# A change to a kernel

A Trainium2 kernel in raw Bass. Each change is traced through the code before it is run; then its result is given, and at the end why.

## The inputs

From the reference program:

~~~python
D_MODEL = 1024
BATCH = 1
SEQ = 512
DEPTH = 1
DEC_BATCH = 1
DEC_SEQ = 1024
PAST_LEN = 128
N_MEM = 256
GRID_W = 64
HEAD_DIM = 64
D_MIX = D_MODEL
D_SGU = D_MIX // 2
SGU_HEADS = D_SGU // HEAD_DIM
D_NA = D_MIX - D_SGU
NA_HEADS = D_NA // HEAD_DIM
D_IN = 2 * D_SGU + 3 * D_NA
CHUNK = 128
NA_KH_MAX = 8
NA_KW = 16
NA_QCOLS = 16
NA_KCOLS = 2 * NA_KW
N_COL_BLOCKS = GRID_W // NA_QCOLS
XA_HEADS = 4
XA_HEAD_DIM = 128
D_XA = XA_HEADS * XA_HEAD_DIM
N_GROUPS = 4
EXPERTS_PER_GROUP = 8
N_EXPERTS = N_GROUPS * EXPERTS_PER_GROUP
TOP_K_IN_GROUP = 2
D_EXPERT = 128
EPS = 1e-6
kernel_name = 'hymba_gmlp_natten_hmoe_encoder'
_drawn_inputs = setup_inputs
def setup_inputs(seed: int = 0) -> dict:
    key = jax.random.key(seed)
    ks = jax.random.split(key, 32)
    nrm = lambda k, shape, s: jax.random.normal(k, shape, jnp.float32) * s
    gain = lambda k, shape: 1.0 + 0.02 * jax.random.normal(k, shape, jnp.float32)
    L = DEPTH
    return {
        'x_prompt': nrm(ks[0], (BATCH, SEQ, D_MODEL), 1.0),
        'x_sample': nrm(ks[1], (DEC_BATCH, DEC_SEQ, D_MODEL), 1.0),
        'mem_prompt': nrm(ks[2], (BATCH, N_MEM, D_MODEL), 1.0),
        'mem_sample': nrm(ks[3], (DEC_BATCH, N_MEM, D_MODEL), 1.0),
        'g_mix': gain(ks[4], (L, D_MODEL)),
        'w_in': nrm(ks[5], (L, D_MODEL, D_IN), D_MODEL ** -0.5),
        'g_sgu_v': gain(ks[6], (L, D_SGU)),
        'sgu_w': nrm(ks[7], (L, SGU_HEADS, CHUNK, CHUNK), CHUNK ** -0.5),
        'sgu_b': 1.0 + nrm(ks[8], (L, SGU_HEADS, CHUNK), 0.02),
        'na_rpb': nrm(ks[9], (L, NA_HEADS, 2 * NA_KH_MAX - 1, 2 * NA_KW - 1), 0.1),
        'g_out_a': gain(ks[10], (L, D_SGU)),
        'g_out_b': gain(ks[11], (L, D_NA)),
        'w_out': nrm(ks[12], (L, D_MIX, D_MODEL), D_MIX ** -0.5),
        'g_xattn': gain(ks[13], (L, D_MODEL)),
        'g_mem': gain(ks[14], (L, D_MODEL)),
        'w_xq': nrm(ks[15], (L, D_MODEL, D_XA), D_MODEL ** -0.5),
        'w_xkv': nrm(ks[16], (L, D_MODEL, 2 * D_XA), D_MODEL ** -0.5),
        'w_xo': nrm(ks[17], (L, D_XA, D_MODEL), D_XA ** -0.5),
        'g_moe': gain(ks[18], (L, D_MODEL)),
        'w_router_group': nrm(ks[19], (L, D_MODEL, N_GROUPS), D_MODEL ** -0.5),
        'w_router_expert': nrm(ks[20], (L, D_MODEL, N_EXPERTS), D_MODEL ** -0.5),
        'w_exp_gate': nrm(ks[21], (L, N_EXPERTS, D_MODEL, D_EXPERT), D_MODEL ** -0.5),
        'w_exp_up': nrm(ks[22], (L, N_EXPERTS, D_MODEL, D_EXPERT), D_MODEL ** -0.5),
        'w_exp_down': nrm(ks[23], (L, N_EXPERTS, D_EXPERT, D_MODEL), D_EXPERT ** -0.5),
        'g_final': gain(ks[24], (D_MODEL,)),
    }
def setup_inputs(seed=0):
    import zlib
    import numpy as np
    out = dict(_drawn_inputs(seed))
    spreads = {}
    factors = {'g_sgu_v': 3.302,
     'sgu_b': 3.382,
     'g_out_a': 2.897,
     'g_out_b': 2.825,
     'g_xattn': 8.0,
     'g_mem': 5.429,
     'g_final': 8.114,
     'g_moe': 8.0}
    for name, (base, spread) in spreads.items():
        noise = np.random.default_rng([zlib.crc32(name.encode()), seed]).standard_normal(out[name].shape)
        drawn = base * np.exp(spread * noise) if base else spread * noise
        out[name] = __import__('jax').numpy.asarray(drawn.astype(out[name].dtype))
    for name, factor in factors.items():
        out[name] = (out[name] * factor).astype(out[name].dtype)
    return out
~~~

## The kernel

This version passes the check below. Parts that the changes do not touch are left out, as marked.

~~~python
import concourse.bass as bass
from concourse import mybir
from contextlib import ExitStack
F32 = mybir.dt.float32
F32R = mybir.dt.float32r
I32 = mybir.dt.int32
ALU = mybir.AluOpType
ACT = mybir.ActivationFunctionType
AX = mybir.AxisListType.X
P = 128
D = 1024
KT = D // P
SEQ_P, SEQ_S = 512, 1024
T = SEQ_P + SEQ_S
NT = T // P
CH = 512
NCH = T // CH
N_MEM = 256
HALF = 512
NH = 8
HD = 64
NPAIR = NH // 2
GW = 64
KC = 32
QC = 16
QROWS = 4
GTOK = QROWS * GW
NKG = T // GTOK
KREL = 12
XH = 4
NG, EPG = 4, 8
NE = NG * EPG
FE = 128
EPS = 1e-6
MASKED = -1.0e30
NA_SCALE = HD ** -0.5
XA_SCALE = P ** -0.5
NA_GROUPS = [((0, 1), 4, False), ((0, 1), 0, False),
             ((2, 3), 4, False), ((2, 3, 4), 0, True), ((3, 4, 5), 0, True), ((4, 5), 0, False)]
COL_START = [0, 8, 24, 32]
NOVER = (2 * T + NE * (P - 1)) // P - NE
NOVER += 4 - NOVER % 4
NBLK = NE + NOVER
TG = 4
RING = 6
W_RING = 10
OVER_SLOTS = (2, 6, 8, 9, 0, 1)
AHEAD = 6
EARLY = 4
# ... lines 50 to 56 stand in the diff
    with ctx:
        def sem(name):
            return ctx.enter_context(nc.semaphore(name))
        def pair(name):
            return [sem(f"{name}_{j}") for j in range(2)]
        used = [0]
        def at(kb, *shape, dt=F32):
            used[0] += 1
            base = nc.sbuf_base + (-nc.sbuf_base) % 32
            return nc.alloc_sbuf_tensor_at(f"at_{kb}_{used[0]}".replace(".", "_"), [P, *shape], dt, offset=base + int(kb * 1024))[:]
        bank = [ctx.enter_context(nc.psum_tensor(f"bank{i}", [P, 512], F32)) for i in range(8)]
        def dram(name, shape, dt=F32):
            return nc.dram_tensor(name, shape, dt, kind="Internal").ap()
        y_mix = dram("y_mix", [T, 2 * HALF])
        v_att = dram("v_att", [T, HALF])
        rpb_pad = dram("rpb_pad", [NH * 15, 96])
        xn_moe = dram("xn_moe", [T, D])
        y_tok = dram("y_tok", [N_EARLY + 2 * T, D])
        h_kept = dram("h_kept", [T, D])
        xT_hi_all, xT_lo_all = dram("xT_hi_all", [P, KT, T]), dram("xT_lo_all", [P, KT, T])
        ident = at(192, P)
        small = at(192.5, 224)
        g_mix, g_xattn, g_mem, g_out = (small[:, 8 * n:8 * n + 8] for n in range(4))
        sgu_b = small[:, 40:48]
        neg_half = small[:, 48:49]
        eps = small[:, 49:50]
        ms = small[:, 64:96]
        ms_eps = small[:, 96:128]
        rs = small[:, 128:160]
        na_st = small[:, 160:192]
        xa_st = small[:, 192:224]
        w_uvv = [at(16 * n, KT, HALF) for n in range(3)]
        x_in = [at(144 + 4 * j, D) for j in range(2)]
        w_uvv_lo = [at(16 * n, KT, HALF, dt=F32R) for n in range(3)]
        w_uvv_hi = [at(96 + 16 * n, KT, HALF, dt=F32R) for n in range(3)]
        x_hi = [at(152 + 4 * j, KT, P, dt=F32R) for j in range(2)]
        x_T = [at(160 + 4 * j, KT, P) for j in range(2)]
        x_lo = [at(160 + 4 * j, KT, P, dt=F32R) for j in range(2)]
        v_g, v_n, u_g, mixed, y_a = (at(168 + 2 * n, HALF) for n in range(5))
        y_an = [at(178 + 2 * j, HALF) for j in range(2)]
        v_st = [at(182 + 2 * j, HALF) for j in range(2)]
        sq_junk = at(186, HALF)
        x_junk0, x_junk = at(168, D), at(188, D)
        sgu_nat = at(188, NH, P)
        sgu_wT = at(194, NH, P)
        gv_row = at(198, HALF)
        na_bias = [at(kb, 2, 2, KREL, KC) for kb in (108, 96, 120, 108)]
        na_bias_row = [at(kb + 6, 2, 2, KREL, KC) for kb in (108, 96, 120, 108)]
        w_qk = [at(132 + 4 * j, KT, P) for j in range(2)]
        w_qk_hi = [at(kb, KT, P, dt=F32R) for kb in (140, 194)]
        w_qk_lo = [at(132 + 4 * j, KT, P, dt=F32R) for j in range(2)]
        xT_hi = [at(kb, KT, CH, dt=F32R) for kb in (48, 80, 16)]
        xT_lo = [at(kb, KT, CH, dt=F32R) for kb in (64, 32, 0)]
        bias_src = at(200, 3, 15, KC)
# ... lines 111 to 119 left out
        w_out_hi = [at(kb, KT, HALF, dt=F32R) for kb in (80, 168)]
# ... lines 121 to 124 left out
        y_hi = [at(kb, KT, P, dt=F32R) for kb in (202, 104)]
        y_lo = [at(116 + 4 * j, KT, P, dt=F32R) for j in range(2)]
        yb_junk = at(200, HALF)
        mem_in = [at(kb, D) for kb in (108, 112, 184, 188)]
        mem_junk = at(152, D)
        mem_T = [at(kb, KT, N_MEM) for kb in (160, 108)]
        mem_lo = [at(kb, KT, N_MEM, dt=F32R) for kb in (160, 108)]
        mem_hi = [at(kb, KT, N_MEM, dt=F32R) for kb in (152, 194)]
        w_xk, w_xv = at(128, KT, HALF), at(48, KT, HALF)
        w_xk_lo, w_xv_lo = at(128, KT, HALF, dt=F32R), at(48, KT, HALF, dt=F32R)
        w_xk_hi = [at(kb, KT, P, dt=F32R) for kb in (124, 144, 148, 72)]
# ... lines 136 to 138 left out
        hs = [at(kb, D) for kb in (104, 76, 124, 72)]
        w_xq, w_xq_lo = at(128, KT, HALF), at(128, KT, HALF, dt=F32R)
        w_xq_hi = [at(kb, KT, P, dt=F32R) for kb in (124, 144, 148, 72)]
# ... lines 142 to 144 left out
        h_T = [[at(kb, KT // 2, CH) for kb in kbs] for kbs in H_T_KB]
        h_lo = [[at(kb, KT // 2, CH, dt=F32R) for kb in kbs] for kbs in H_T_KB]
        h_hi = [at(kb, KT, CH, dt=F32R) for kb in (168, 48)]
        q_x = [at(kb, XH, CH) for kb in (152, 160, 194)]
        p_x = [at(108 + 2 * n, 2, N_MEM) for n in range(4)]
        pT_x = at(48, XH, 2, CH)
        o_hi, o_lo = at(128, XH, CH, dt=F32R), at(136, XH, CH, dt=F32R)
        gm_row = at(188, D)
        r_T = [at(144 + 4 * j, KT, P) for j in range(2)]
        w_rt = at(202, KT, NG + NE)
        logit = at(203.25, NT, NG + NE)
        gate = at(205, 2, NT)
        rank_of, first_of = at(205.25, 2, NT), at(205.375, 2, NT)
        slot_src = at(205.5, NBLK, dt=I32)
        slot_dst = at(206.5, NBLK, dt=I32)
        second = at(206.75, NBLK)
        over_e = at(205.75, NOVER, dt=I32)
        over_n = at(206.25, 1, dt=I32)
        chosen_e = at(152, NT, NE)
        so_far = at(153.5, NT + 1, NE)
        one = [at(kb, 2, TG, NE) for kb in (155.25, 164.25)]
        sel = at(156.25, TG, NE)
        one_rank = at(156.75, 2, TG, NE)
        in_place = [at(158 + 2 * k, TG, P, dt=F32R) for k in range(2)]
        in_block = at(162, 2, TG, NE, dt=F32R)
        rs8 = [at(163 + 0.125 * n, TG, EPG) for n in range(8)]
        rs1 = [at(164 + 0.03125 * n, TG) for n in range(8)]
        gates = [at(187.75 + 0.0625 * n, NT) for n in range(4)]
        r11 = at(168, NE, NT - 1)
        r23 = at(170, NOVER, NE)
        over_one, over_at_one = at(168, NT, NE), at(169.5, NT, NE)
        over_e_sums = [at(173 + 0.125 * n, NE) for n in range(4)]
        over_f = at(173.5, NOVER)
        rank_i, place_i = (at(kb, 2, NT, dt=I32) for kb in (174, 174.125))
        over_small = [at(174.25 + 0.125 * n, 2, NT) for n in range(5)]
        over_place = [at(188 + 2 * n, TG, P, dt=F32R) for n in range(2)]
        over_block = [at(175 + 0.5 * n, TG, NOVER, dt=F32R) for n in range(2)]
        iota_e = at(193.375, NE)
        iota_b = at(193.5, NOVER)
        iota_j = at(193.625, NT - 1)
        first_g = at(193.6875, NG)
        first_e = at(193.75, EPG)
        token = at(193.8125, 2, 2 * NT)[:, :, 0:NT]
        before = at(184.25, P)
        ones = at(184.75, P)
        iota_p = at(187, P)
        iota_blk = at(187.5, NBLK)
        slots_kb = [48, 60, 108, 0, 12, 24, 84, 36, 72, 96]
        w_gu = [at(kb, 2, KT, FE) for kb in slots_kb]
        w_gu_lo = [at(kb, 2, KT, FE, dt=F32R) for kb in slots_kb]
        w_dn = [at(kb + 8, D) for kb in slots_kb]
        w_gu_hi = [at(kb, 2, KT, FE, dt=F32R) for kb in (194, 160)]
        x_g = [at(120 + 4 * j, D) for j in range(RING)]
        x_gT = [at(144 + 4 * j, KT, P) for j in range(2)]
        x_gT_hi = [at(144 + 4 * j, KT, P, dt=F32R) for j in range(2)]
        x_gT_lo = [at(152 + 4 * j, KT, P, dt=F32R) for j in range(2)]
        y_st = [at(176 + 4 * j, D) for j in range(2)]
        silu_g = [at(184 + 0.5 * j, FE) for j in range(2)]
        e_out = [at(185 + 0.5 * j, FE) for j in range(2)]
        act_T = [at(186 + 0.5 * j, P) for j in range(2)]
# ... lines 205 to 211 stand in the diff
        w_in_here = [pair(f"w_in_here_{n}") for n in range(3)]
        g_mix_here = sem("g_mix_here")
        xT_stored, xT_here = pair("xT_stored"), [sem(f"xT_here_{n}") for n in range(NCH)]
        consts_here = sem("consts_here")
        sgu_w_gv_here = sem("sgu_w_gv_here")
        x_here = pair("x_here")
        w_qk_here = w_in_here[1]
        bias_here = sem("bias_here")
        vals_here = [sem(f"vals_here_{part}") for part in range(3)]
        v_stored, ya_stored = pair("v_stored"), pair("ya_stored")
        na_stored = pair("na_stored")
        pool_made, fill_made = (sem(n) for n in ("pool_made", "fill_made"))
        MADE_CONST, MADE_BIAS, MADE_LAST_BIAS, MADE_ROUTE = 4, 8, 9, 22
        x_sq, x_rs, xs_ready, xt_done = (pair(n) for n in ("x_sq", "x_rs", "xs_ready", "xt_done"))
        x_eps = sem("x_eps")
        xf_evac = sem("xf_evac")
        g_sgu_t, sgu_evac = sem("g_sgu_t"), sem("sgu_evac")
        v_done, u_done, v_gelu, u_gelu, v_sq, v_rs, vn_ready, mix_done, mix_bias, ya_mul, ya_sq, vya_eps, ya_rs, yan_ready = (
            sem(n) for n in ("v_done", "u_done", "v_gelu", "u_gelu", "v_sq", "v_rs", "vn_ready", "mix_done",
                             "mix_bias", "ya_mul", "ya_sq", "vya_eps", "ya_rs", "yan_ready"))
        att_done, att_copied = sem("att_done"), sem("att_copied")
        chunk2_done, qk_done, qk_evac_v, qk_evac_s = sem("chunk2_done"), pair("qk_done"), pair("qk_evac_v"), pair("qk_evac_s")
        hi_made, lo_made = sem("hi_made"), sem("lo_made")
        s_done, s_biased, p_exp, s_rcp = (sem(n) for n in ("s_done", "s_biased", "p_exp", "s_rcp"))
        pt_done, pt_evac_s, pt_evac_v, o_done, o_evac = (
            sem(n) for n in ("pt_done", "pt_evac_s", "pt_evac_v", "o_done", "o_evac"))
        w_out_here, w_kv_xo_here, w_xq_rt_here = (sem(n) for n in ("w_out_here", "w_kv_xo_here", "w_xq_rt_here"))
        rows_here, xr_here = pair("rows_here"), pair("xr_here")
        yb_ready, yt_done = pair("yb_ready"), pair("yt_done")
        yT_evac, wo_done, h_added = sem("yT_evac"), sem("wo_done"), pair("h_added")
        mem_here = sem("mem_here")
        n_sq, n_eps, n_rs, n_ready, nt_done, nt_evac = (sem(n) for n in ("n_sq", "n_eps", "n_rs", "n_ready", "nt_done", "nt_evac"))
        xn_stored = [sem(f"xn_stored_{n}") for n in range(4)]
        h_moved = sem("h_moved")
        mm_done, mm_evac = sem("mm_done"), sem("mm_evac")
        sx_done, sx_max, sx_neg, px_exp, sx_rcp, px_ready, ptx_done, ptx_evac = (
            sem(n) for n in ("sx_done", "sx_max", "sx_neg", "px_exp", "sx_rcp", "px_ready", "ptx_done", "ptx_evac"))
        route, route_exp, exp_done, chosen, count_done, slot_ready = (
            sem(n) for n in ("route", "route_exp", "exp_done", "chosen", "count_done", "slot_ready"))
        slots_done, table_ready = (
            sem(n) for n in ("slots_done", "table_ready"))
        w_e_here = [sem(f"w_e_here_{n}") for n in range(W_RING)]
        xg_here = [sem(f"xg_here_{n}") for n in range(RING)]
        xgt_done, xg_hi, xg_lo, gu_done, e_silu, e_act, act_turned, act_evac, y_done, y_evac_s, y_evac_v = (
            sem(n) for n in ("xgt_done", "xg_hi", "xg_lo", "gu_done", "e_silu", "e_act", "act_turned", "act_evac",
                             "y_done", "y_evac_s", "y_evac_v"))
        y_sent = pair("y_sent")
        f_add, f_out = sem("f_add"), sem("f_out")
        yg_here, out_sent = [*rows_here, *(sem(f"yg_here_{n}") for n in range(2, AHEAD))], sem("out_sent")
        patch_here = [*x_here, *xT_stored]
        sum_done = wo_done
        y_filled = mem_here
        def patch_count(t):
            return (16 * (NT // 2 - 1) if t % 4 < 2 else 32 * NT // 2) + 32
        def added_count(t):
            return 2 * len(BY_PE) + 2 * (BY_DVE.index(t) + 1)
        def n_final(t):
            return FINAL_ORDER.index(t)
        def with_halves(t):
            return n_final(t) + 1 + len([u for u in BY_PE if n_final(u) <= n_final(t)])
        def y_landed(eng, t):
            eng.wait_ge(yg_here[t % AHEAD], yg_count(t))
            if 0 < t < EARLY:
                eng.wait_ge(patch_here[t % 4], patch_count(t))
# ... lines 276 to 499 left out
        def _(sp):
# ... lines 501 to 665 left out
            for k in range(2):
                for row in (N_EARLY + k * T, k * EARLY * P):
                    sp.dma_start(y_tok[row:row + EARLY * P], a["x_prompt"][0][0:EARLY * P]).then_inc(y_filled, 16)
            for t in range(2 * TPC):
                keep_rows(t)
            sp.wait_ge(mm_done, n_groups["o", NCH - 1, XH - 1] + 1)
            for e in range(3):
                load_expert(e)
            sp.wait_ge(h_moved, 16 * 2 * TPC)
            sp.wait_ge(n_ready, n_norms["moe", 2] + 1)
            load_expert(3)
            sp.wait_ge(n_ready, n_norms["moe", 5] + 1)
            load_expert(4)
            keep_rows(8)
            sp.wait_ge(h_moved, 16 * 9)
            sp.wait_ge(n_ready, n_norms["moe", 8] + 1)
            load_expert(5)
            for t in (9, 10, 11):
                keep_rows(t)
            sp.wait_ge(mm_done, n_groups["xo", NT - 1, 1] + 1)
            load_expert(6)
            sp.wait_ge(h_moved, 16 * NT)
            sp.wait_ge(n_ready, n_norms["moe", 11] + 1)
            load_expert(7)
            sp.wait_ge(mm_done, len(groups))
            for j in range(4):
                sp.wait_ge(xn_stored[j], 16 * NT // 4)
            load_expert(8)
            load_expert(9)
            for e in range(W_RING, NE):
                sp.wait_ge(gu_done, e - W_RING + 1)
                load_gate_up(e, e % W_RING)
                sp.wait_ge(y_done, e - W_RING + 1)
                load_down(e, e % W_RING)
            sp.wait_ge(table_ready, 4)
            def load_overflow(b, j, n, i, half):
                slot, _ = over_weights(n, i)
                e = sp.value_load(over_e[0:1, bass.ds(b - NE, 1)], min_val=0, max_val=NE - 1)
                sp.wait_ge(y_done, b - RING + 1)
                load_gate_up(e, slot)
                load_down(e, slot)
            overflow_blocks(sp, load_overflow)
            sp.wait_ge(y_done, 28)
            for t in range(NT):
                sp.dma_start(H[:, t], h_kept[t * P:(t + 1) * P]).then_inc(h_moved, 16)
            sp.dma_start(gf_row, a["g_final"].partition_broadcast(P)).then_inc(consts_here, 16)
            def load_y(t):
                if t >= AHEAD:
                    sp.wait_ge(yg_here[t % AHEAD], yg_count(t - AHEAD))
                for k in range(2):
                    row = N_EARLY + k * T + t * P
                    sp.dma_start(y_g[t][k], y_tok[row:row + P]).then_inc(yg_here[t % AHEAD], 16)
            for j in range(2):
                sp.wait_ge(y_sent[j], 16 * NE // 2)
            for t in range(EARLY):
                load_y(t)
            used = sp.value_load(over_n[0:1, 0:1], min_val=0, max_val=NOVER)
# ... lines 723 to 728 stand in the diff
                g, base = t // 2, 0 if t < SEQ_P // P else SEQ_P // GTOK
                y = y_prompt if t < SEQ_P // P else y_sample
                y = y[0, (g - base) * GTOK:(g - base + 1) * GTOK].rearrange("(r n c) d -> n c r d", n=4, c=QC)
                for n in range(2):
                    sp.dma_start(y[2 * (t % 2) + n], y_g[t][0][n * HD:(n + 1) * HD]).then_inc(out_sent, 16)
            sp.wait_ge(out_sent, 32 * NT)
            for j in range(4):
                sp.wait_ge(xn_stored[j], 16 * NT // 4)
        @blk.gpsimd
        def _(pool):
            xp, xsm = a["x_prompt"][0], a["x_sample"][0]
            pool.memset(neg_half, -0.5).then_inc(pool_made, 1)
            pool.memset(eps, EPS).then_inc(pool_made, 1)
            pool.memset(ident, 0.0).then_inc(pool_made, 1)
            pool.wait_ge(pool_made, 3)
            pool.affine_select(out=ident, in_=ident, compare_op=ALU.not_equal, fill=1.0, base=0,
                               pattern=[[-1, P]], channel_multiplier=1).then_inc(pool_made, 1)
            def rsqrt(col, squares, n_sq, eps_sem, n_eps, out_sem):
                pool.wait_ge(squares, n_sq)
                pool.tensor_tensor(ms_eps[:, col:col + 1], ms[:, col:col + 1], eps, ALU.add).then_inc(eps_sem, 1)
                pool.wait_ge(eps_sem, n_eps)
                pool.tensor_tensor(rs[:, col:col + 1], ms_eps[:, col:col + 1], neg_half, ALU.pow).then_inc(out_sem, 1)
            def load_x(rows, i, j):
                pool.wait_ge(xt_done[j], i)
                pool.dma_start(x_in[j], rows).then_inc(x_here[j], 16)
            def norm_x(i, j):
                rsqrt(j, x_sq[j], i + 1, x_eps, 2 * i + j + 1, x_rs[j])
            def store_xT(i, j):
                t = 2 * i + j
                pool.wait_ge(lo_made, (LO_X0 if is_first(i, j) else split_x(t)) + 1)
                for whole, part in ((xT_hi_all, x_hi), (xT_lo_all, x_lo)):
                    pool.dma_start(whole[:, :, bass.ds(t * P, P)], part[j].bitcast(F32)).then_inc(xT_stored[j], 16)
            def tile_work(i, j, last, next_rows):
                t = 2 * i + j
                if j == 0:
                    norm_x(i, 1)
                    if is_first(i, j):
                        store_xT(0, 0)
                elif not last:
                    norm_x(i + 1, 0)
                if next_rows is not None:
                    load_x(next_rows(j), i + 1, j)
                rsqrt(2, v_sq, t + 1, vya_eps, 2 * t + 1, v_rs)
                if not last:
                    store_xT(*((i, 1) if j == 0 else (i + 1, 0)))
                rsqrt(3, ya_sq, t + 1, vya_eps, 2 * t + 2, ya_rs)
            norm_x(0, 0)
            for j in range(2):
                tile_work(0, j, False, lambda j: xp[(2 + j) * P:(3 + j) * P])
            with pool.Fori(1, NT // 2 - 1) as i:
                for j in range(2):
                    tile_work(i, j, False, lambda j: xsm[bass.ds((2 * (i + 1) + j) * P - SEQ_P, P)])
            pool.wait_ge(bias_here, 32 + 16 * 3 * QC)
            pool.tensor_scalar(bias_src, bias_src, 1.0 / NA_SCALE, 0.0, ALU.mult, ALU.add).then_inc(pool_made, 1)
# ... lines 783 to 803 left out
                pool.memset(so_far[:, 0], 0.0).then_inc(pool_made, 1)
                pool.wait_ge(pool_made, MADE_ROUTE - 1)
                pool.affine_select(out=before, in_=before, compare_op=ALU.is_gt, fill=0.0, base=0,
                                   pattern=[[1, P]], channel_multiplier=-1).then_inc(pool_made, 1)
            for n in range(len(norms)):
                rsqrt(norm_col(n), n_sq, n + 1, n_eps, n + 1, n_rs)
                if n == n_norms["moe", 0]:
                    routing_constants()
            pool.wait_ge(mm_done, len(groups))
            pool.wait_ge(xn_stored[2], 16 * NT // 4)
            for j in range(RING):
                pool.memset(x_g[j], 0.0).then_inc(pool_made, 1)
            pool.wait_ge(pool_made, MADE_ROUTE + RING)
            pool.wait_ge(table_ready, 1)
            for j in range(4):
                pool.wait_ge(xn_stored[j], 16 * NT // 4)
            def gather(b):
                pool.indirect_dma_start(out=x_g[b % RING], out_offset=None, in_=xn_moe,
                                        in_offset=bass.IndirectOffsetOnAxis(ap=slot_src[:, b:b + 1], axis=0),
                                        bounds_check=T - 1, oob_is_err=False).then_inc(xg_here[b % RING], 16)
            def scatter(b):
                pool.wait_ge(y_evac_s, b + 1)
                pool.wait_ge(y_evac_v, b + 1)
                pool.indirect_dma_start(out=y_tok, out_offset=bass.IndirectOffsetOnAxis(ap=slot_dst[:, b:b + 1], axis=0), in_=y_st[b % 2],
                                        in_offset=None, bounds_check=N_EARLY + 2 * T - 1, oob_is_err=False).then_inc(y_sent[b % 2], 16)
            for b in range(RING):
                gather(b)
            pool.wait_ge(y_filled, 16 * 8)
            pool.wait_ge(table_ready, 2)
            for b in range(NE):
                pool.wait_ge(xgt_done, 2 * (b + 1))
                if b + RING == NE:
                    pool.wait_ge(table_ready, 4)
                gather(b + RING)
                scatter(b)
            used = pool.value_load(over_n[0:1, 0:1], min_val=0, max_val=NOVER)
            with ExitStack() as nested:
                for b in range(NE, NBLK):
                    nested.enter_context(pool.If(used > b - NE))
                    if b + RING < NBLK:
                        pool.wait_ge(xgt_done, 2 * (b + 1))
                        gather(b + RING)
                    scatter(b)
            def patch(t):
                pool.wait_ge(yg_here[t % AHEAD], yg_count(t))
                for k in range(2):
                    pool.indirect_dma_start(out=y_g[t][k], out_offset=None, in_=y_tok,
                                            in_offset=bass.IndirectOffsetOnAxis(ap=patch_row[:, k, t:t + 1], axis=0),
                                            bounds_check=N_EARLY - 1, oob_is_err=False).then_inc(patch_here[t % 4], 16)
            def final_rsqrt(t):
                col, n = n_final(t), with_halves(t)
                mean = ms[:, col:col + 1]
                if t in BY_PE:
                    pool.wait_ge(n_sq, len(norms) + n)
# ... lines 858 to 864 stand in the diff
                if 2 + n < EARLY:
                    patch(2 + n)
        @blk.scalar
        def _(act):
            def square_x(i, j):
                first = isinstance(i, int) and i == 0
                if first:
                    act.wait_ge(rows_here[j], 16)
                else:
                    act.wait_ge(x_here[j], 16 * i)
                if not first:
                    act.wait_ge(g_sgu_t, 3)
                if not is_first(i, j):
                    act.wait_ge(x_sq[1 - j], i + j)
                nc.scalar.activation(x_junk0 if first else x_junk, x_in[j], ACT.Square,
                                     scale=D ** -0.5, accum_out=ms[:, j:j + 1]).then_inc(x_sq[j], 1)
            def split_w_in(n, half):
                ks = slice(KT // 2 * half, KT // 2 * (half + 1))
                act.wait_ge(w_in_here[n][half], 16)
                make_hi(act, HI_W_IN[n, half], w_uvv_hi[n][:, ks], w_uvv[n][:, ks])
            def split_x_tile(i, j):
                t = 2 * i + j
                act.wait_ge(xf_evac, 2 * (t + 1))
                if not is_first(i, j):
                    act.wait_ge(att_done, t - 1)
                    act.wait_ge(xT_stored[j], 32 * i)
                make_hi(act, HI_X0 if is_first(i, j) else split_x(t), x_hi[j], x_T[j])
            def split_w(i, j):
                act.wait_ge(w_qk_here[j], 16 * (i + 2))
                act.wait_ge(qk_done[j], i)
                make_hi(act, split_w_qk(i, j), w_qk_hi[j], w_qk[j])
            act.dma_start(g_rows[0:KT], a["g_mix"][0].rearrange("(k p) -> k p", p=P)).then_inc(g_mix_here, 16)
            square_x(0, 0)
            split_w_in(1, 0)
            split_x_tile(0, 0)
            split_w_in(1, 1)
            for half in range(2):
                split_w_in(0, half)
            square_x(0, 1)
            for half in range(2):
                split_w_in(2, half)
            def copy_att(i, j):
                t = 2 * i + j
                act.wait_ge(att_done, t + 1)
                act.wait_ge(v_stored[j], 16 * i)
                nc.scalar.activation(v_st[j], bank[4][:], ACT.Copy).then_inc(att_copied, 1)
                act.wait_ge(att_copied, t + 1)
                act.dma_start(v_att[bass.ds(t * P, P)], v_st[j]).then_inc(v_stored[j], 16)
            def tile_work(i, j, last):
                t = 2 * i + j
                nxt = (i, 1) if j == 0 else (i + 1, 0)
                if last:
                    copy_att(i, j)
                elif is_first(i, j):
# ... lines 919 to 1135 left out
            for t in FINAL_ORDER:
                col = n_final(t)
                if t in BY_DVE:
                    act.wait_ge(f_add, added_count(t))
# ... lines 1140 to 1142 left out
                m = BY_PE.index(t)
# ... lines 1144 to 1148 left out
        def _(dve):
# ... lines 1150 to 1509 left out
            def patch_rows():
                for k, first in ((0, 2 * T), (1, T + EARLY * P)):
                    row = over_small[0][:, k, 0:EARLY]
                    step(nc.vector.scalar_tensor_tensor(row, is_over[:, k, 0:EARLY], float(-FAR), token[:, k, 0:EARLY], ALU.mult, ALU.add))
# ... lines 1514 to 1524 left out
            def overflow_table():
# ... lines 1526 to 1532 left out
                step(nc.vector.tensor_scalar(second_at, code, float(-T), float(T - EARLY * P), ALU.is_ge, ALU.mult))
                step(nc.vector.tensor_scalar(early, source, float(EARLY * P), None, ALU.is_lt))
                step(nc.vector.scalar_tensor_tensor(back, second_at, float(N_EARLY), early, ALU.add, ALU.mult))
                nc.vector.scalar_tensor_tensor(slot_dst[:, cols], code, float(2 * T + N_EARLY), back, ALU.add, ALU.subtract).then_inc(table_ready, 1)
            def make_diag(m):
                for k in range(2):
                    nc.vector.tensor_scalar(diag[m][k], ident, gate[:, k, BY_PE[m]:BY_PE[m] + 1], None, ALU.mult).then_inc(f_add, 1)
# ... lines 1540 to 1564 left out
                dve.wait_ge(xgt_done, 2 * b + 2)
                dve.wait_ge(gu_done, b - 1)
                nc.vector.tensor_copy(x_gT[j][:, 4:8], bank[1][:].rearrange("p (k t) -> p k t", k=4)).then_inc(xg_lo, 2)
            def gated(b, j):
                dve.wait_ge(e_silu, b + 1)
                dve.wait_ge(act_turned, b - 1 if not isinstance(b, int) or b >= 1 else 0)
                nc.vector.tensor_tensor(e_out[j], silu_g[j], bank[2 + j][:, FE:2 * FE], ALU.mult).then_inc(e_act, 1)
            def evac_y(b, j, half):
                dve.wait_ge(y_done, b + 1)
                dve.wait_ge(y_sent[j], 16 * half)
                nc.vector.tensor_copy(y_st[j][:, HALF:], bank[6][:]).then_inc(y_evac_v, 1)
            for h in range(2):
                split_expert(0, h)
            keep_experts(2)
            gate_values()
            count_overflow()
            split_xg(0)
            for b in range(NE):
                if b + 1 < NE:
                    split_xg(b + 1)
                    split_expert(b + 1, 0)
                else:
                    copy_xg(NE, NE % 2)
                gated(b, b % 2)
                if b + 1 < NE:
                    split_expert(b + 1, 1)
                overflow_work(b)
                if b >= 1:
                    evac_y(b - 1, (b - 1) % 2, (b - 1) // 2)
            evac_y(NE - 1, (NE - 1) % 2, (NE - 1) // 2)
            def overflow(b, j, n, i, half):
                gated(b, j)
                copy_xg(b + 1, 1 - j)
                evac_y(b, j, half)
            dve.wait_ge(table_ready, 4)
            overflow_blocks(dve, overflow)
            dve.wait_ge(consts_here, 16 * 7)
            dve.wait_ge(h_moved, 16 * 2 * NT)
            def add_experts(t):
                y_landed(dve, t)
                for k in range(2):
                    if k == 1:
                        dve.wait_ge(f_add, added_count(t) - 1)
                    nc.vector.scalar_tensor_tensor(H[:, t], y_g[t][k], gate[:, k, t:t + 1], H[:, t], ALU.mult, ALU.add).then_inc(f_add, 1)
            def scale_rows(t):
                col = n_final(t)
                dve.wait_ge(n_rs, len(norms) + col + 1)
                r = rs[:, col:col + 1]
                if t in BY_DVE:
                    nc.vector.scalar_tensor_tensor(y_g[t][0], H[:, t], r, gf_row, ALU.mult, ALU.mult).then_inc(f_out, 1)
                    return
                for half, b in enumerate(SUM_BANKS[BY_PE.index(t) % 3]):
                    cols = slice(half * HALF, (half + 1) * HALF)
                    nc.vector.scalar_tensor_tensor(y_g[t][0][:, cols], bank[b][:], r, gf_row[:, cols], ALU.mult, ALU.mult).then_inc(f_out, 1)
# ... lines 1619 to 1629 stand in the diff
                scale_rows(t)
        @blk.tensor
        def _(pe):
            pe.wait_ge(pool_made, MADE_CONST)
            def transpose_x(i, j):
                pe.wait_ge(xs_ready[j], i + 1)
                pe.wait_ge(xf_evac, 2 * (2 * i + j))
                for k in range(KT):
                    last = nc.tensor.transpose(bank[k // 4][:, (k % 4) * P:(k % 4 + 1) * P], x_in[j][:, k * P:(k + 1) * P], ident)
                last.then_inc(xt_done[j], 1)
            def project(i, j, out, n, done):
                split_products(out[:], [(x_hi[j][:, k], x_lo[j][:, k], w_uvv_hi[n][:, k], w_uvv_lo[n][:, k])
                                        for k in range(KT)]).then_inc(done, 1)
            def project_first_v():
                halves = [range(KT // 2 * half, KT // 2 * (half + 1)) for half in range(2)]
                for half, ks in enumerate(halves):
                    pe.wait_ge(hi_made, max(HI_W_IN[1, half], HI_X0) + 1)
                    for k in ks:
                        nc.tensor.matmul(bank[2][:], x_hi[0][:, k], w_uvv_hi[1][:, k], start=(k == 0), stop=False)
                    pe.wait_ge(lo_made, LO_X0 + 1)
                    for k in ks:
                        nc.tensor.matmul(bank[2][:], x_lo[0][:, k], w_uvv_hi[1][:, k], start=False, stop=False)
                for half, ks in enumerate(halves):
                    pe.wait_ge(lo_made, LO_W_IN[1, half] + 1)
                    for k in ks:
                        last = nc.tensor.matmul(bank[2][:], x_hi[0][:, k], w_uvv_lo[1][:, k], start=False, stop=(k == KT - 1))
                last.then_inc(v_done, 1)
            def project_first(out, n, done):
                for k in range(KT):
                    if n == 2 and k == KT // 2:
                        turn_gating_weights()
                    if k % (KT // 2) == 0:
                        pe.wait_ge(lo_made, LO_W_IN[n, k // (KT // 2)] + 1)
                    nc.tensor.matmul(out[:], x_hi[0][:, k], w_uvv_hi[n][:, k], start=(k == 0), stop=False)
                    nc.tensor.matmul(out[:], x_hi[0][:, k], w_uvv_lo[n][:, k], start=False, stop=False)
                    last = nc.tensor.matmul(out[:], x_lo[0][:, k], w_uvv_hi[n][:, k], start=False, stop=(k == KT - 1))
                last.then_inc(done, 1)
            def turn_gating_weights():
                pe.wait_ge(sgu_w_gv_here, 32)
                for n in range(2):
                    for h in range(4 * n, 4 * n + 4):
                        turned = nc.tensor.transpose(bank[6 + n][:, (h % 4) * P:(h % 4 + 1) * P], sgu_nat[:, h], ident)
                    turned.then_inc(g_sgu_t, 1)
            pe.wait_ge(g_mix_here, 16)
            nc.tensor.transpose(bank[7][:, 0:KT], g_rows[0:KT], ident[0:KT, 0:KT]).then_inc(g_sgu_t, 1)
            transpose_x(0, 0)
            def tile_work(i, j, last):
                t = 2 * i + j
                first = is_first(i, j)
                if not first:
                    pe.wait_ge(lo_made, split_x(t) + 1)
                if last:
                    pe.wait_ge(att_copied, t)
                    project(i, j, bank[4], 2, att_done)
# ... lines 1684 to 1934 left out
                pe.wait_ge(xg_lo, 2 * b)
                for k in range(KT):
                    mm = nc.tensor.transpose(bank[k // 4][:, (k % 4) * P:(k % 4 + 1) * P], x_g[n].rearrange("p (q k) -> p k q", k=KT)[:, k], ident)
                    if k % 4 == 3:
                        mm.then_inc(xgt_done, 1)
            def gate_up(b):
                j = b % 2
                pe.wait_ge(lo_made, split_expert_at(b, 1) + 1 - XH * NCH)
                pe.wait_ge(xg_lo, 2 * (b + 1))
                if b >= 2:
                    pe.wait_ge(e_act, b - 1)
                split_products(bank[2 + j][:, 0:2 * FE].rearrange("p (h f) -> p h f", h=2),
                               [(x_gT_hi[j][:, k], x_gT_lo[j][:, k], w_gu_hi[j][:, :, k], w_gu_lo[b % W_RING][:, :, k])
                                for k in range(KT)]).then_inc(gu_done, 1)
            def gate_up_whole(b, j, slot, n_loads):
                pe.wait_ge(w_e_here[slot], 48 * (n_loads + 1))
                pe.wait_ge(xg_hi, 2 * (b + 1))
                pe.wait_ge(xg_lo, 2 * (b + 1))
                pe.wait_ge(e_act, b - 1)
                for k in range(KT):
                    mm = nc.tensor.matmul(bank[2 + j][:, 0:2 * FE].rearrange("p (h f) -> p h f", h=2), x_gT[j][:, k], w_gu[slot][:, :, k],
                                          start=(k == 0), stop=(k == KT - 1))
                mm.then_inc(gu_done, 1)
            def transpose_act(b, j):
                pe.wait_ge(e_act, b + 1)
                pe.wait_ge(act_evac, b)
                nc.tensor.transpose(bank[4][:, 0:P], e_out[j], ident).then_inc(act_turned, 1)
            def down(b, j, slot):
                pe.wait_ge(act_evac, b + 1)
                pe.wait_ge(y_evac_s, b)
                pe.wait_ge(y_evac_v, b)
                for k in range(2):
                    mm = nc.tensor.matmul(bank[5 + k][:], act_T[j], w_dn[slot][:, k * HALF:(k + 1) * HALF], start=True, stop=True)
                mm.then_inc(y_done, 1)
            transpose_xg(0, 0, 0)
            for b in range(NE):
                transpose_xg(b + 1, (b + 1) % RING, (b + 1) // RING)
                gate_up(b)
                if b >= 1:
                    down(b - 1, (b - 1) % 2, (b - 1) % W_RING)
                if 8 <= b < 14:
                    overflow_slots(b - 8)
                transpose_act(b, b % 2)
            down(NE - 1, (NE - 1) % 2, (NE - 1) % W_RING)
            def overflow(b, j, n, i, half):
                slot, n_loads = over_weights(n, i)
                gate_up_whole(b, j, slot, n_loads)
                transpose_xg(b + 1, *over_rows(n + 1, i))
                transpose_act(b, j)
                down(b, j, slot)
            pe.wait_ge(table_ready, 4)
            overflow_blocks(pe, overflow)
            pe.wait_ge(h_moved, 16 * 2 * NT)
            for m, t in enumerate(BY_PE):
# ... lines 1989 to 1999 stand in the diff
                    for half in range(2):
                        last = nc.tensor.matmul(bank[banks[half]][:], diag[m][k], y_g[t][k][:, half * HALF:(half + 1) * HALF],
                                                start=False, stop=(k == 1))
                last.then_inc(sum_done, 1)
        return nc
INPUTS = ["x_prompt", "x_sample", "mem_prompt", "mem_sample", "g_mix", "w_in", "g_sgu_v", "sgu_w", "sgu_b", "na_rpb",
          "g_out_a", "g_out_b", "w_out", "g_xattn", "g_mem", "w_xq", "w_xkv", "w_xo", "g_moe", "w_router_group",
          "w_router_expert", "w_exp_gate", "w_exp_up", "w_exp_down", "g_final"]
def kernel(**inputs):
    import numpy as np
    import concourse.bacc as bacc
    from concourse.bass_utils import run_bass_kernel_spmd
    nc = bacc.Bacc("TRN2", target_bir_lowering=False, num_devices=1)
    arrays, aps = {}, {}
    for name in INPUTS:
        v = np.ascontiguousarray(inputs[name])
        arrays[f"in_{name}"] = v
        aps[name] = nc.dram_tensor(f"in_{name}", v.shape, mybir.dt.from_np(v.dtype), kind="ExternalInput").ap()
    outs = [nc.dram_tensor(f"out_{n}", (1, rows, D), F32, kind="ExternalOutput").ap() for n, rows in (("prompt", SEQ_P), ("sample", SEQ_S))]
    hymba_encoder(nc, aps, *outs)
    r = run_bass_kernel_spmd(nc, [arrays], core_ids=[0])
    return tuple(r.results[0][n] for n in ("out_prompt", "out_sample"))
~~~

## The check

Each version is built for the chip and then run in the instruction-level simulator with its race detector on. The run must end, and the outputs must be finite and agree with the reference within bounds. A version can fail by a data race, a semaphore race, a deadlock, NaN or inf, wrong values, a read of memory that it has not written, or a refusal by the build. The simulator fills memory that was never written with NaN and refuses most reads of bytes that still belong to an earlier tile. The race detector takes semaphore waits and drains, with what follows from them, as order. Queue order serves between TensorE's matmuls and transposes, except in the row-tile case below; on another engine it does not order a compute instruction's write after an earlier compute instruction's read, whatever the distance. It also counts as data races, when nothing orders them, two engines on one PSUM bank and 32-partition quadrant, reads included; two matmuls from different row tiles of one tiling mode into one bank and quadrant; and two Pool instructions in which different Q7 cores both read or both write the same 16 partitions, the cores being counted from each operand's start partition. A wait on an engine's compute instruction covers its earlier compute instructions. Most reads of SBUF or PSUM bytes last written under another tensor's name are refused, padding included.

## Change 1, to the kernel above

~~~diff
--- before.py
+++ after.py
@@ -50,7 +50,7 @@
 N_EARLY = 2 * EARLY * P
 FAR = 2 * T
 FINAL_ORDER = (0, 4, 5, 1, 6, 2, 8, 3, 10, 7, 11, 9)
-BY_PE = (1, 2, 3, 7, 9)
+BY_PE = (0, 1, 2, 3, 7, 9)
 BY_DVE = tuple(t for t in FINAL_ORDER if t not in BY_PE)
 def hymba_encoder(nc, a, y_prompt, y_sample):
     ctx = ExitStack()
@@ -205,7 +205,7 @@
         patch_row = at(205.875, 2, EARLY, dt=I32)
         over_to = [at(170 + 0.125 * n, NOVER) for n in range(4)]
         y_g = [[at(kb + 4 * n, D) for n in range(2)] for kb in (152, 160, 168, 194, 48, 56, 64, 72, 80, 88, 96, 104)]
-        diag = [[at(kb + 0.5 * k, P) for k in range(2)] for kb in (202, 203, 204, 112, 113)]
+        diag = [[at(kb + 0.5 * k, P) for k in range(2)] for kb in (202, 203, 204, 112, 113, 114)]
         SUM_BANKS = ((4, 7), (0, 1), (2, 3))
         gf_row = at(188, D)
         blk = ctx.enter_context(nc.Block())
@@ -723,6 +723,8 @@
             sp.wait_ge(y_sent[0], 16 * (NE // 2) + 16 * ((used + 1) // 2))
             sp.wait_ge(y_sent[1], 16 * (NE // 2) + 16 * (used // 2))
             for t in range(EARLY, NT):
+                if t == EARLY + 2:
+                    sp.wait_ge(patch_here[1], patch_count(1))
                 load_y(t)
             for t in FINAL_ORDER:
                 sp.wait_ge(f_out, with_halves(t))
@@ -858,7 +860,7 @@
                     pool.tensor_tensor(mean, mean, ms[:, NT + col:NT + col + 1], ALU.add).then_inc(n_eps, 1)
                     pool.wait_ge(n_eps, len(norms) + n - 1)
                 rsqrt(col, n_sq, len(norms) + n, n_eps, len(norms) + n, n_rs)
-            pool.wait_ge(f_add, 2 * len(BY_PE))
+            pool.wait_ge(f_add, 2 * 3 + 1)
             patch(1)
             for n, t in enumerate(FINAL_ORDER):
                 final_rsqrt(t)
@@ -1619,11 +1621,11 @@
             used = dve.value_load(over_n[0:1, 0:1], min_val=0, max_val=NOVER)
             dve.wait_ge(y_sent[0], 16 * (NE // 2) + 16 * ((used + 1) // 2))
             dve.wait_ge(y_sent[1], 16 * (NE // 2) + 16 * (used // 2))
-            for m in (3, 4):
+            for m in range(3, len(BY_PE)):
                 make_diag(m)
-            add_experts(0)
+            for t in BY_DVE[0:2]:
+                add_experts(t)
             scale_rows(0)
-            add_experts(BY_DVE[1])
             for t in FINAL_ORDER[1:]:
                 if t in BY_DVE[1:-1]:
                     add_experts(BY_DVE[BY_DVE.index(t) + 1])
@@ -1989,11 +1991,13 @@
                 if m >= 3:
                     pe.wait_ge(f_out, with_halves(BY_PE[m - 3]))
                 banks = SUM_BANKS[m % 3]
-                if m > 0:
+                if m == 1:
+                    pe.wait_ge(f_add, 2 * 3 + 1)
+                elif m > 1:
                     y_landed(pe, t)
                 for half in range(2):
                     nc.tensor.matmul(bank[banks[half]][:], ident, H[:, t, half * HALF:(half + 1) * HALF], start=True, stop=False)
-                if m == 0:
+                if m <= 1:
                     y_landed(pe, t)
                 pe.wait_ge(f_add, 2 * (m + 1))
                 for k in range(2):
~~~

### Trace

**Step 1. The hunks, in order.**
- `BY_PE` gains tile 0 at index 0. `BY_DVE` becomes (4, 5, 6, 8, 10, 11), and every index m of the old PE tiles rises by one.
- `diag` gains a sixth pair at kb 114 and 114.5.
- SP waits on `patch_here[1]` before `load_y(6)`.
- Pool's wait before `patch(1)` falls from `2 * len(BY_PE)` (10) to 7.
- DVE makes diagonals 3, 4, 5, then adds tiles 4 and 5, then scales tile 0.
- PE at m == 1 waits `f_add` 7 before the residual matmuls, and `y_landed` comes after them.

**Step 2. The count on `f_add`.** Each `make_diag` gives two increments. The old code printed `for m in (3, 4)` and waited for 10, so diagonals 0 to 2 are made earlier, at 6; their loop is left out. Now diagonal 3 gives 7 and 8, diagonal 4 gives 9 and 10, diagonal 5 gives 11 and 12. `added_count(4)` = 12 + 2 = 14, and inside `add_experts(4)` the wait for k = 1 is 13, met by its own k = 0. Tile 11 ends at 24. In `FINAL_ORDER[1:]`, `BY_DVE[1:-1]` is (5, 6, 8, 10): t = 5 adds 6, t = 6 adds 8, t = 8 adds 10, t = 10 adds 11. With 4 and 5 added up front, each DVE tile is added once, in index order and before its scaling. PE's waits `2 * (m + 1)` run from 2 to 12. The counts agree.

**Step 3. `f_out` and the bank ring.** `with_halves` along the order gives: 0→2, 4→3, 5→4, 1→6, 6→7, 2→9, 8→10, 3→12, 10→13, 7→15, 11→16, 9→18. `scale_rows` now takes the two-half branch for tile 0, giving 2. PE takes banks (4,7), (0,1), (2,3) and repeats. m = 3 (tile 3) waits 2, m = 4 (tile 7) waits 6, m = 5 (tile 9) waits 9. Each is the second half of the DVE's read of those very banks. ACT's squares of a bank precede that through `n_sq`, Pool's `rsqrt`, `n_rs` and DVE. No two engines meet on a bank.

**Step 4. Pool's mean for tile 0.** With col 0 and n = 2, Pool waits `n_sq` at len(norms)+2, adds `ms[:, 12]` into `ms[:, 0]`, raises `n_eps` to len(norms)+1, waits for that, and `rsqrt` raises it to len(norms)+2. Tile 4 then has n = 3. Column 12 is new as a second-half column, but `ms` has 32 columns. ACT writes both halves in the `m = BY_PE.index(t)` branch, whose waits and junk destination are left out.

**Step 5. Does `patch(1)` start too early at 7?** It gathers from `y_tok` rows that overflow scatters write. The seventh increment is the first instruction of `make_diag(3)`, which stands after DVE's two waits on `y_sent` for `used` blocks. An increment of 7 therefore implies that the scatters landed. Only DVE increments `f_add` in the printed lines, so no other increment can meet the count. `yg_here[1]` orders the gather after the load of the same bytes. The lower count loses nothing that the patch needs.

**Step 6. PE at m == 0, tile 0.** `H` is covered by `h_moved, 16 * 2 * NT`. Banks 4 and 7 at m = 0 are as before: bank 4's last reader is behind `act_evac, b + 1` in the last `down`. What differs is that the diagonal matmuls no longer wait for a patch. `y_landed(pe, 0)` tests only `yg_here[0]`. Does tile 0 need a patch? The condition `0 < t < EARLY` excludes it, and the old DVE path used the same function for it, while Pool issues only `patch(1)`, `patch(2)` and `patch(3)`. An expert takes at most 128 picks from tile 0's 128 tokens, a token picking distinct experts, so none passes a block of 128. `diag[0]` is covered by `f_add` 2. The data are whole.

**Step 7. PE at m == 1 on banks 0 and 1.** The last writer there in the expert phase is PE's `transpose_xg(b + 1)`, read by copies on DVE (bank 1) and another engine (bank 0, left out; ACT by the semaphore pairing). Can the residual matmul at `start=True` overtake those reads? DVE's `copy_xg` stands before its `evac_y`, hence before diagonal 3, and the wait at 7 covers it. The other side is reached by DVE's `y_sent`, Pool's `y_evac_s` wait, and that engine's earlier work. Before the change, banks 0 and 1 waited through `patch(1)` on a later DVE point (`f_add` 10), after the same `y_sent` waits. The chain is the same, only shorter. Then `y_landed(pe, 1)` stands before the diagonal matmuls, which read `y_g[1]`.

**Step 8. Space for `diag[5]`.** Kb 114 to 115 lies past `y_g[11]` (104 to 112) and `diag[4]` (113 to 114), and before `x_g` at 120. It overlaps weight slot 2 (108 to 120), an overflow slot. DVE writes it after the `y_sent` waits, so each use of the slot has passed through `y_done` and evacuation. DVE writes both halves under this name before PE's wait for 12. fp32 SBUF operands are legal there.

**Step 9. Deadlock through the new SP wait.** `patch_count(1)` = 16·5 + 32 = 112 on `x_here[1]`, reached by the two gathers of `patch(1)`. Those need `f_add` 7 and `load_y(1)`, both of which precede any need for tile 6. Tiles 4 and 5 are loaded before the wait, which is all that DVE's first two additions use. `scale_rows(0)` needs PE's m = 0 sum, then ACT, then Pool; Pool's `patch(1)` precedes that and waits on nothing from it. `patch(2)` follows `final_rsqrt(0)`, and PE's m = 2 waits for it without blocking tile 0. DVE's `add_experts(6)` needs `load_y(6)`, freed by `patch(1)`. There is no cycle.

**Step 10. Reuse of `y_g[0][0]`.** DVE overwrites it in `scale_rows(0)` while PE read it as a moving operand. `n_rs` follows `n_sq`, which needs both squares of a bank whose sum is announced by `last.then_inc(sum_done, 1)`. PE's reads are complete. SP then stores it after `f_out` 2.

**Step 11. What stays open.** ACT's first square may now run before the last scatters land, since it follows PE's m = 0 rather than DVE's additions. Its junk destination is unseen, so nothing in the printed lines makes this a fault.

**Step 12. Forecast.** No printed line yields a race, a cycle or a wrong count. The riskiest new access is PE's early write of banks 0 and 1 at m = 1, closed by `pe.wait_ge(f_add, 2 * 3 + 1)` behind DVE's `y_sent` waits. The version is expected to pass, with the unseen ACT lines as the remaining doubt.

Verdict before the run: it passes the check (chance of passing: 85 in 100).

### Result

The version passed the check.

## Why change 1 passed

A near version failed with a data race:

~~~text
PsumBankConflict: PSUM bank conflict (core 0): PE WRITE(bank1) and the earlier DVE READ(bank1) both use PSUM bank 1, partitions 0-31, and nothing orders them: the earlier instruction is DVE instruction #1208 and engine PE is only synchronized with DVE instructions through #1207.
Prior Instruction I-6650 : DVE TensorCopy out=[dt.float32@at_148_250_298_set+512:[[1024, 128], [1, 512]]] in=[dt.float32@bank1_set:[[512, 128], [1, 512]]]  update:S[xg_lo]+=2
[cut]
~~~

From that version to this one:

~~~diff
--- before.py
+++ after.py
@@ -1992,5 +1992,7 @@
                     pe.wait_ge(f_out, with_halves(BY_PE[m - 3]))
                 banks = SUM_BANKS[m % 3]
-                if m > 1:
+                if m == 1:
+                    pe.wait_ge(f_add, 2 * 3 + 1)
+                elif m > 1:
                     y_landed(pe, t)
                 for half in range(2):
~~~

With tile 0 first in `BY_PE`, PE's m = 0 no longer waits for a patch: `y_landed` tests one only if `0 < t < EARLY`. Of the scatters, `load_y(0)` follows only the `y_sent` count of the first `NE` blocks, so it does not cover the last overflow block. The `f_add` count of 2 is no help either, as its diagonals are made before `range(3, len(BY_PE))`. Formerly tile 1 at m = 0 waited for `patch(1)`, hence for DVE past the overflow.

So at m = 1 the residual matmuls into banks 0 and 1 need an order of their own. In `overflow`, DVE does `gated`, then `copy_xg`, then `evac_y`. PE's last `transpose_act` waits `e_act, b + 1`, which `gated` meets, and of DVE's evacuations its last `down` waits only for `y_evac_v, b`, which the previous block meets. The final copy out of bank 1 stays uncovered. The near version, whose m = 1 has no wait there, fails on it: PE's write of bank1 against DVE TensorCopy #1208, which updates `xg_lo` by 2 (likely the last `copy_xg`), with PE synchronized only through #1207.

`pe.wait_ge(f_add, 2 * 3 + 1)` closes it. The seventh increment is the first of `make_diag(3)`, behind DVE's `y_sent` waits, and a wait on an engine's compute instruction covers its earlier compute instructions. The bank rule is in the check and the message; the Trainium skill's PSUM page makes such a collision a hardware error.

The trace in hindsight. The forecast was right. Step 7 decided it: it named banks 0 and 1 at m = 1, DVE's `copy_xg` and the wait at 7, the pair of the near version's message. Recounted, 7, the `f_out` numbers and 112 for `patch_count(1)` hold. Among the points that rested on left-out lines were ACT's squares in steps 4 and 11, the reader of bank 0 in step 7, and the slot ranking behind step 6's claim that tile 0 cannot overflow. For the tested inputs the pass settles these in the simulator; other routings and the chip are not run.

To carry over. When a reordered list changes which tile comes first, check which waits the old first tile carried for free, here `patch(1)`, and whether the next write into a PSUM bank still has an order after the other engine's last read of it.
